# A change to a kernel

A Trainium2 kernel in Tile. Each change is traced through the code before it is run; then its result is given, and at the end why.

## The inputs

From the reference program:

~~~python
D_MODEL = 1024
BATCH = 1
SEQ = 1024
DEPTH = 1
DEC_BATCH = 8
DEC_SEQ = 8
PAST_LEN = 1024
PAGE_SIZE = 128
N_META = 16
ATTN_HEADS = 4
HEAD_DIM = 64
V_DIM = 2 * HEAD_DIM
ATTN_WIDTH = ATTN_HEADS * V_DIM
CONV_WIDTH = D_MODEL - ATTN_WIDTH
QK_COLS = ATTN_HEADS * 2 * HEAD_DIM
IN_COLS = 2 * QK_COLS + ATTN_WIDTH + 3 * CONV_WIDTH
CONV_K = 3
D_FF = 2816
Q_BLOCK = 128
RMS_EPS = 1e-6
SUBLN_EPS = 1e-5
NEG_INF = -1e30
kernel_name = "hymba_diffattn_shortconv_macaron_step"
_drawn_inputs = setup_inputs
def setup_inputs(seed: int = 0) -> dict:
    key = jax.random.key(seed)
    ks = jax.random.split(key, 32)
    n_pages = PAST_LEN // PAGE_SIZE
    n_used = DEC_BATCH * n_pages
    n_pool = n_used + n_used // 4
    f32 = jnp.float32
    def nrm(k, shape, scale):
        return jax.random.normal(k, shape, f32) * scale
    def gain(k):
        return 1.0 + nrm(k, (DEPTH, D_MODEL), 0.05)
    page_table = jax.random.permutation(ks[0], n_pool)[:n_used].reshape(DEC_BATCH, n_pages).astype(jnp.int32)
    return {
        "x_prompt": nrm(ks[1], (BATCH, SEQ, D_MODEL), 1.0),
        "x_sample": nrm(ks[2], (DEC_BATCH, DEC_SEQ, D_MODEL), 1.0),
        "cache_k": nrm(ks[3], (DEPTH, n_pool, PAGE_SIZE, ATTN_HEADS, 2, HEAD_DIM), 1.0),
        "cache_v": nrm(ks[4], (DEPTH, n_pool, PAGE_SIZE, ATTN_HEADS, V_DIM), 1.0),
        "state_conv": nrm(ks[5], (DEPTH, DEC_BATCH, CONV_K - 1, CONV_WIDTH), 1.0),
        "page_table": page_table,
        "meta_tokens": nrm(ks[6], (N_META, D_MODEL), 1.0),
        "ffn1_pre_g": gain(ks[7]),
        "ffn1_w_gate": nrm(ks[8], (DEPTH, D_MODEL, D_FF), D_MODEL ** -0.5),
        "ffn1_w_up": nrm(ks[9], (DEPTH, D_MODEL, D_FF), D_MODEL ** -0.5),
        "ffn1_w_down": nrm(ks[10], (DEPTH, D_FF, D_MODEL), D_FF ** -0.5),
        "ffn1_post_g": gain(ks[11]),
        "mix_pre_g": gain(ks[12]),
        "w_in": nrm(ks[13], (DEPTH, D_MODEL, IN_COLS), D_MODEL ** -0.5),
        "lambda_q1": nrm(ks[14], (DEPTH, HEAD_DIM), 0.1),
        "lambda_k1": nrm(ks[15], (DEPTH, HEAD_DIM), 0.1),
        "lambda_q2": nrm(ks[16], (DEPTH, HEAD_DIM), 0.1),
        "lambda_k2": nrm(ks[17], (DEPTH, HEAD_DIM), 0.1),
        "subln_g": 1.0 + nrm(ks[18], (DEPTH, V_DIM), 0.05),
        "conv_w": nrm(ks[19], (DEPTH, CONV_K, CONV_WIDTH), CONV_K ** -0.5),
        "w_out": nrm(ks[20], (DEPTH, D_MODEL, D_MODEL), D_MODEL ** -0.5),
        "mix_post_g": gain(ks[21]),
        "ffn2_pre_g": gain(ks[22]),
        "ffn2_w_gate": nrm(ks[23], (DEPTH, D_MODEL, D_FF), D_MODEL ** -0.5),
        "ffn2_w_up": nrm(ks[24], (DEPTH, D_MODEL, D_FF), D_MODEL ** -0.5),
        "ffn2_w_down": nrm(ks[25], (DEPTH, D_FF, D_MODEL), D_FF ** -0.5),
        "ffn2_post_g": gain(ks[26]),
    }
def setup_inputs(seed=0):
    import zlib
    import numpy as np
    out = dict(_drawn_inputs(seed))
    spreads = {}
    factors = {'lambda_q1': 8.0, 'subln_g': 2.692, 'ffn2_post_g': 3.556}
    for name, (base, spread) in spreads.items():
        noise = np.random.default_rng([zlib.crc32(name.encode()), seed]).standard_normal(out[name].shape)
        drawn = base * np.exp(spread * noise) if base else spread * noise
        out[name] = __import__('jax').numpy.asarray(drawn.astype(out[name].dtype))
    for name, factor in factors.items():
        out[name] = (out[name] * factor).astype(out[name].dtype)
    return out
~~~

## The kernel

This version passes the check below. Parts that the changes do not touch are left out, as marked.

~~~python
import math
from contextlib import ExitStack
import concourse.bass as bass
import concourse.tile as tile
from concourse import mybir
from concourse._compat import with_exitstack
F32 = mybir.dt.float32
F32R = mybir.dt.float32r
I32 = mybir.dt.int32
AF = mybir.ActivationFunctionType
ALU = mybir.AluOpType
AX = mybir.AxisListType
P = 128
D = 1024
C = D // P
N_META, SEQ = 16, 1024
TP = N_META + SEQ
DB, DT = 8, 8
TS = DB * DT
T = TP + TS
TG = [(0, 384), (384, 768), (768, 1104)]
H, DH, DV = 4, 64, 128
# ... lines 23 to 25 left out
PAGE, NPG = 128, 8
LAMBDA_INIT = 0.8 - 0.6 * math.exp(-0.0)
RMS_EPS, SUBLN_EPS = 1e-6, 1e-5
BW = 1104
# ... lines 30 to 32 left out
def hybrid_step(ctx: ExitStack, tc: tile.TileContext, ins, outs, n_pool, stop=None):
    nc = tc.nc
    pool = lambda name, bufs, space=None: ctx.enter_context(
        tc.tile_pool(name=name, bufs=bufs, **({"space": space} if space else {})))
    const = pool("const", 1)
    tmp = pool("tmp", 3)
# ... lines 39 to 53 stand in the diff
        uid[0] += 1
        return f"{s}_{uid[0]}"
# ... lines 56 to 65 stand in the diff
    onesD = cst[:, K_OND:K_OND + P]
    onesV = cst[:, K_ONV:K_ONV + P]
    gains = const.tile([P, 6, C], F32, name="gains")
    sync.dma_start(gains, ins["gains"])
    misc = const.tile([P, 13], F32, name="misc")
    sync.dma_start(misc, ins["misc"])
    lamv = tmp.tile([P, 4, DH], F32, tag="q", name="lamv", bufs=1)
    sync.dma_start(lamv, ins["lams"].to_broadcast([P, 4, DH]))
    pt = const.tile([1, DB * NPG], I32, name="pt")
    sync.dma_start(pt, ins["page_table"])
    G_F1PRE, G_F1POST, G_MPRE, G_MPOST, G_F2PRE, G_F2POST = range(6)
    for g in (G_F1POST, G_F2POST):
        nc.vector.tensor_scalar(gains[:, g, :], gains[:, g, :], 0.5, None, op0=ALU.mult)
    one = const.tile([1, 1], F32, name="one")
    nc.vector.memset(one, 1.0)
    sub_g = const.tile([P, 1], F32, name="sub_g")
    nc.vector.tensor_scalar(sub_g, misc[:, 12:13], 1.0 - LAMBDA_INIT, None, op0=ALU.mult)
    eps_r = const.tile([P, 1], F32, name="eps_r")
    nc.vector.memset(eps_r, RMS_EPS)
    eps_s = const.tile([P, 1], F32, name="eps_s")
    nc.vector.memset(eps_s, SUBLN_EPS)
    lt = tmp.tile([P, 2, DH], F32, tag="r", name="lt", bufs=2)
    nc.vector.tensor_tensor(lt, lamv[:, 0::2, :], lamv[:, 1::2, :], op=ALU.mult)
    ls = const.tile([P, 2], F32, name="ls")
    nc.vector.tensor_reduce(ls, lt, op=ALU.add, axis=AX.X)
    nc.scalar.activation(ls, ls, AF.Exp)
    lr = const.tile([P, 2], F32, name="lr")
    nc.vector.memset(lr[:, 0:1], 1.0)
    nc.vector.scalar_tensor_tensor(lr[:, 1:2], ls[:, 1:2], -LAMBDA_INIT, ls[:, 0:1],
                                   op0=ALU.add, op1=ALU.subtract)
    sgn = const.tile([P, 1], F32, name="sgn")
    nc.vector.scalar_tensor_tensor(sgn, cst[:, K_SGN + 1:K_SGN + 2], lr[:, 1:2],
                                   cst[:, K_SGN:K_SGN + 1], op0=ALU.mult, op1=ALU.add)
    x_spill = [dram.tile([P, C, b - a], F32, name=f"x_spill{i}") for i, (a, b) in enumerate(TG)]
    x_mid = [dram.tile([P, C, b - a], F32, name=f"x_mid{i}") for i, (a, b) in enumerate(TG)]
# ... lines 101 to 107 stand in the diff
        low_on.tensor_tensor(lo, raw, hi.bitcast(F32), op=ALU.subtract)
        return hi, lo
    def three(ps, lh, ll, rh, rl, first, last):
        nc.tensor.matmul(ps, lh, rh, start=first, stop=False)
        nc.tensor.matmul(ps, lh, rl, start=False, stop=False)
        nc.tensor.matmul(ps, ll, rh, start=False, stop=last)
# ... lines 114 to 120 stand in the diff
        nc.scalar.activation(q, ss_ps, AF.Ln, bias=eps_t)
# ... lines 122 to 129 stand in the diff
            nc.scalar.activation(ss, src, AF.Square)
        else:
            s = temp("sq", n)
            nc.scalar.activation(s, src, AF.Square)
            on.tensor_tensor(ss, ss, s, op=ALU.add)
    def mean_r(r, ss, n):
        ps = bank("st")[:, :n]
        nc.tensor.matmul(ps, onesD, ss, start=True, stop=True)
        return rsqrt(r, ps, n, eps_r, RMS_EPS)
    def norm_r(i, ss):
        n = TG[i][1] - TG[i][0]
        return mean_r(const.tile([P, n], F32, tag=f"R{i}", name=nm("R"), bufs=1), ss, n)
    def act_tiles(i):
        n = TG[i][1] - TG[i][0]
        return (act.tile([P, C, n], F32R, tag=f"ah{i}", name=nm("ah")),
                act.tile([P, C, n], F32R, tag=f"al{i}", name=nm("al")))
    def y_tile(i):
        return yp.tile([P, C, TG[i][1] - TG[i][0]], F32, tag=f"y{i}", name=nm("y"))
    def split_gain(ah, al, x, c, g):
        gc = gains[:, g, c:c + 1]
        nc.scalar.activation(ah[:, c, :], x, AF.Copy, scale=gc)
        nc.vector.scalar_tensor_tensor(al[:, c, :], x, gc, ah[:, c, :].bitcast(F32), op0=ALU.mult, op1=ALU.subtract)
    def junction(i, y, ss, res, g_post, g_pre, dst):
        n = TG[i][1] - TG[i][0]
        xs = []
        for c in range(C):
            xr = temp("xr", n)
            sync.dma_start(xr, res[:, c, :])
            xs.append(xr)
        r = mean_r(temp("r", n), ss, n)
        if g_pre is not None:
            ss2 = temp("ss", n)
            ah, al = act_tiles(i)
# ... lines 163 to 169 stand in the diff
            elif c % 2:
                sync.dma_start(dst[:, c - 1:c + 1, :], y[:, c - 1:c + 1, :])
        if g_pre is None:
            yield None
        else:
            sync.dma_start(dst, y)
            yield ah, al
            yield norm_r(i, ss2)
    class Inputs:
        def __init__(self):
            self.of = [None] * 3
        def __getitem__(self, i):
            return self.of[i]
        def halves(self, i, gen):
# ... lines 184 to 208 stand in the diff
            last = b == len(BLOCKS) - 1
# ... lines 210 to 233 stand in the diff
                t0, t1 = TG[i]
                ps = bank("dn")[:, :t1 - t0]
                s = slice(d * P, (d + 1) * P)
                for f in fs:
                    three(ps, wd[f][0][:, s], wd[f][1][:, s], hid[f][0][:, t0:t1], hid[f][1][:, t0:t1],
                          f == fs[0], f == fs[-1])
                if b == 0:
                    nc.scalar.activation(ys[i][:, d, :], ps, AF.Copy)
                else:
                    nc.vector.tensor_tensor(ys[i][:, d, :], ys[i][:, d, :], ps, op=ALU.add)
# ... lines 244 to 258 stand in the diff
                    for i in range(3):
                        down(i, d)
                        down(i, d + 1)
# ... lines 262 to 275 stand in the diff
                for d in range(C):
                    down(i, d)
                    sq_add(ss, ys[i][:, d, :], d == 0, n, nc.vector)
                gens.append(junction(i, ys[i], ss, res[i], g_post, g_pre, dst[i]))
            for i in range(3):
                if fetch:
                    part(first, second, nxt, gens, i)
                else:
                    first(i)
                    second(i)
                    next(gens[i])
        return nxt, gens, pre
    fetch_ffn = lambda w: lambda: [split_unit(w[0, x], nc.gpsimd) for x in range(2)]
    pre = fetch_ffn(ins["w1_gu"])()
    def enter(i):
        n = TG[i][1] - TG[i][0]
        x = y_tile(i)
        ah, al = act_tiles(i)
        ss = temp("ss", n)
        for c in range(C):
            sync.dma_start(x[:, c, :], ins[f"x{i}"][:, c, :])
            split_gain(ah, al, x[:, c, :], c, G_F1PRE)
            sq_add(ss, x[:, c, :], c == 0, n, nc.gpsimd)
        yield ah, al
        yield norm_r(i, ss)
    a, gens = Inputs(), [enter(i) for i in range(3)]
# ... lines 302 to 328 stand in the diff
            for m in range(2):
                r = slice(m * DH, (m + 1) * DH)
                nc.vector.tensor_copy(qs[r, u, :, m * 8:m * 8 + 8], x[r, TP:T].rearrange("p (b q) -> p b q", b=DB))
        else:
            nc.vector.tensor_copy(ks[:, u - 4, :], x[:, T - 80:T])
            sync.dma_start(outs["k_t"][u - 4], x[:, :T])
    def load_qk(h, new):
        q1, kh, kl = [], [], []
        for m in range(2):
            raws = []
            for u in (h, 4 + h):
                raw = raw_tile(TP)
                for half in range(2):
                    sync.dma_start(raw[half * DH:(half + 1) * DH, :], qk_spill[u, m * DH:(m + 1) * DH, :])
                raws.append(raw)
            q = new()
            nc.scalar.activation(q, raws[0], AF.Copy)
            nc.gpsimd.tensor_tensor(q[DH:P, :], raws[0][DH:P, :], q[DH:P, :].bitcast(F32), op=ALU.subtract)
            k_, l_ = new(), new()
            nc.scalar.activation(k_, raws[1], AF.Copy)
            nc.gpsimd.tensor_tensor(l_, raws[1], k_.bitcast(F32), op=ALU.subtract)
            q1.append(q)
            kh.append(k_)
            kl.append(l_)
        return q1, (kh, kl)
    vt = [yp.tile([P, n, 512], F32R, tag=f"y{i}", name=f"vt{i}") for i, n in enumerate((6, 6, 5))]
    v_low8 = const.tile([P, 512], F32R, name="v_low8")
    v_new = const.tile([P, 512], F32, name="v_new")
    def v_of(j, low):
        x = 2 * j + low
        return v_low8 if x == 17 else vt[x // 6][:, x % 6, :]
    def v_proj():
        units = [split_unit(w_in[8 + u], nc.gpsimd) for u in range(4)]
        for j in range(9):
            t0, t1 = j * P, min((j + 1) * P, T)
            i = t0 // 384
            n = t1 - t0
            o = t0 - TG[i][0]
            ps = bank("mm")[:n]
            for c in range(C):
                wh, wl = units[c // 2]
                s = slice((c % 2) * 512, (c % 2) * 512 + 512)
                xh, xl = a[i][0][:, c, o:o + n], a[i][1][:, c, o:o + n]
                nc.tensor.matmul(ps, xh, wh[:, s], start=(c == 0), stop=False)
                nc.tensor.matmul(ps, xh, wl[:, s], start=False, stop=False)
                nc.tensor.matmul(ps, xl, wh[:, s], start=False, stop=(c == C - 1))
            v = v_new if j == 8 else work()[:, :512]
            rt = bank("dn")
            nc.tensor.matmul(rt[:n, 0:1], a[i][2][0:1, o:o + n], one, start=True, stop=True)
            rc = small.tile([P, 1], F32, tag="rc", name=nm("rc"))
            nc.vector.tensor_copy(rc[:n], rt[:n, 0:1])
            nc.scalar.activation(v[:n], ps, AF.Copy, scale=rc[:n])
            sync.dma_start(outs["v"][t0:t1, :], v[:n])
            vh, vl = v_of(j, 0)[:n], v_of(j, 1)[:n]
            nc.vector.tensor_copy(vh, v[:n])
            nc.gpsimd.tensor_tensor(vl, v[:n], vh.bitcast(F32), op=ALU.subtract)
    def conv_chunk(j):
        rc, rh, rb = proj(16 + j), proj(20 + j), proj(12 + j)
        u = work()
# ... lines 388 to 394 stand in the diff
            t0, t1 = prompt_part(i)
            n = t1 - t0
            pc = rc(i)
            R = a[i][2]
            cs = temp("xr", T1 - T0)
            nc.scalar.activation(cs, pc, AF.Copy)
            nc.gpsimd.tensor_tensor(cs, cs, R, op=ALU.mult)
            ph = rh(i)
            nc.vector.tensor_tensor(cs, cs, ph, op=ALU.mult)
            nc.gpsimd.tensor_tensor(u[:, 2 + t0:2 + t1], cs[:, :n], R[:, :n], op=ALU.mult)
            y = temp("ss", T1 - T0)
            nc.vector.tensor_scalar(y[:, :n], u[:, t0:t1], taps[0], None, op0=ALU.mult)
            for t in (1, 2):
                nc.vector.scalar_tensor_tensor(y[:, :n], u[:, t0 + t:t1 + t], taps[t], y[:, :n], op0=ALU.mult, op1=ALU.add)
            if i == 2:
                v3 = lambda ap: ap.rearrange("p (b q) -> p b q", b=DB)
                nc.vector.tensor_tensor(us[:, :, 2:10], v3(cs[:, n:n + TS]), v3(R[:, n:n + TS]), op=ALU.mult)
                yy = v3(y[:, n:n + TS])
                nc.vector.tensor_scalar(yy, us[:, :, 0:8], taps[0], None, op0=ALU.mult)
# ... lines 414 to 421 stand in the diff
        sq = temp("sq", n)
# ... lines 423 to 429 stand in the diff
    def prompt_jobs(h, qk):
        he = slice(h * DV, (h + 1) * DV)
        pairs = {}
        def scores(qi):
            (q1, (kh, kl)) = qk[h]
            rows = N_META if qi == 0 else P
            q0 = 0 if qi == 0 else N_META + (qi - 1) * P
# ... lines 437 to 443 stand in the diff
                    k0, k1 = cuts[x], cuts[x + 1]
                    ps = bank("qk")[:rows, :k1 - k0]
                    lt = q1[m][:, q0:q0 + rows]
                    nc.tensor.matmul(ps, lt, kh[m][:, k0:k1], start=True, stop=False)
                    nc.tensor.matmul(ps, lt, kl[m][:, k0:k1], start=False, stop=True)
                    if x == npc - 1:
                        if qi == 0:
# ... lines 451 to 455 left out
                    nc.vector.tensor_tensor_reduce(p[m][:rows, k0:k1], ps, mk, scale=DH ** -0.5, scalar=-3e38,
                                                   op0=ALU.add, op1=ALU.max, accum_out=mx[:rows, m, x:x + 1])
            return rows, nk, npc, p, mx
        def weights(got):
            rows, nk, npc, p, mx = got
            nm_ = small.tile([P, 2], F32, tag="nm", name=nm("nm"))
            nc.vector.tensor_reduce(nm_[:rows], mx[:rows, :, :npc], op=ALU.max, axis=AX.X, negate=True)
            sm = small.tile([P, 2], F32, tag="sm", name=nm("sm"))
# ... lines 464 to 467 left out
            nc.vector.tensor_tensor(sm[:rows], sm[:rows], lr[:rows], op=ALU.mult)
            nc.gpsimd.tensor_scalar(p[1][:rows, :nk], p[1][:rows, :nk], sm[:rows, 1:2], 1.0, op0=ALU.mult, op1=ALU.mult)
            nc.vector.scalar_tensor_tensor(p[0][:rows, :nk], p[0][:rows, :nk], sm[:rows, 0:1], p[1][:rows, :nk],
                                           op0=ALU.mult, op1=ALU.add)
            return p[0]
# ... lines 473 to 479 stand in the diff
            pairs[pr] = tiles
            zero = lambda ap: nc.gpsimd.memset(ap.bitcast(F32), 0.0)
            for x in (0, 2):
                zero(tiles[qa // 2][:, x + qa % 2, lead:lead + P])
                zero(tiles[qb // 2][:N_META, x + qb % 2, lead:lead + P])
                if pr == 0:
                    zero(tiles[0][:, x:x + 2, 0:lead])
                    zero(tiles[1][:N_META, x, 0:lead])
            return tiles
        def flip(aw, qi):
            pr = max(qi - 1, 0) // 2
            rows = N_META if qi == 0 else P
            if qi == 0 or (qi % 2 and pr):
                halves(pr)
            tiles = pairs[pr]
            off = 0 if qi == 0 else (N_META if pr == 0 else 0) + (qi - 1) % 2 * P
            def out(ps, j0, n, kr):
                for j in range(j0, j0 + n, 2):
# ... lines 498 to 501 left out
                    nc.scalar.activation(dh, src, AF.Copy)
                    nc.vector.tensor_tensor(dl, src, dh.bitcast(F32), op=ALU.subtract)
            for j0 in range(0, qi, 4):
                js = range(j0, min(j0 + 4, qi))
                ps = bank("fl")
# ... lines 507 to 510 left out
            ps = bank("fl")
            nc.tensor.transpose(ps[:N_META, :rows], aw[:rows, qi * P:qi * P + N_META], ident[:rows, :rows])
            t = tiles[qi // 2]
            dh, dl = t[:N_META, qi % 2, off:off + rows], t[:N_META, 2 + qi % 2, off:off + rows]
            nc.scalar.activation(dh, ps[:N_META, :rows], AF.Copy)
            nc.vector.tensor_tensor(dl, ps[:N_META, :rows], dh.bitcast(F32), op=ALU.subtract)
            if qi and qi % 2 == 0:
                w = 272 if pr == 0 else 256
                po = bank("po")[:, :w]
                for j in range(qi + 1):
                    t, jj = tiles[j // 2], j % 2
                    kr = N_META if j == qi else P
                    three(po, v_of(j, 0)[:kr, he], v_of(j, 1)[:kr, he], t[:kr, jj, :w], t[:kr, 2 + jj, :w],
                          j == 0, j == qi)
                c0 = 0 if pr == 0 else N_META + pr * 256
# ... lines 526 to 542 stand in the diff
                n = 512 if x < 2 else 80
                if x < 2:
                    for g in range(4):
                        for h in range(H):
                            nc.tensor.matmul(ps[32 * h:32 * h + 32, g * P:(g + 1) * P], qs[:, h, b, :],
                                             kt[4 * x + g][:, h * P:(h + 1) * P],
                                             start=True, stop=True, tile_position=(0, 32 * h))
                    mk = cst[:, K_MASK:K_MASK + 1].to_broadcast([P, n])
                else:
                    for h in range(H):
                        nc.tensor.matmul(ps[32 * h:32 * h + 32, :80], qs[:, h, b, :], ks[:, h, :],
                                         start=True, stop=True, tile_position=(0, 32 * h))
# ... lines 555 to 561 stand in the diff
            nm_ = small.tile([P, 2], F32, tag="nm", name=nm("nm"))
            nc.vector.tensor_reduce(nm_[:, 0:1], mx[:, 0, :3], op=ALU.max, axis=AX.X, negate=True)
            sm = small.tile([P, 2], F32, tag="sm", name=nm("sm"))
            nc.scalar.activation(p[:, :1104], p[:, :1104], AF.Exp, bias=nm_[:, 0:1], accum_out=sm[:, 0:1])
            nc.vector.reciprocal(sm[:, 0:1], sm[:, 0:1])
            nc.vector.tensor_tensor(sm[:, 0:1], sm[:, 0:1], sgn, op=ALU.mult)
            comb = small.tile([P, 32], F32, tag="comb", name=nm("comb"), bufs=2)
            nc.vector.tensor_scalar(comb, cst[:, K_E:K_E + 32], sm[:, 0:1], None, op0=ALU.mult)
            ps = bank("sa")
# ... lines 571 to 577 stand in the diff
        def values(at):
            pv = bank("sa")
            for r in range(2):
                for g in range(4):
                    j = 4 * r + g
# ... lines 583 to 589 stand in the diff
            ps = bank("sa")
            for h in range(H):
                nc.tensor.matmul(ps[:, h * 8:h * 8 + 8], ob[:, h * DV:(h + 1) * DV], cst[:, K_SEL + 8 * h:K_SEL + 8 * h + 8],
                                 start=True, stop=True)
            nc.vector.tensor_copy(o_s[:, :, b, :], ps[:, :32].rearrange("p (h q) -> p h q", h=H))
            if b == DB - 1:
# ... lines 596 to 678 stand in the diff
    ins = {k: nc.dram_tensor(f"in_{k}", v.shape, mybir.dt.from_np(v.dtype), kind="ExternalInput").ap()
           for k, v in arrays.items()}
    shapes = {"k_t": (H, P, T), "v": (T, 512), "conv_p": (4, P, 2), "conv_s": (4, P, DB, 2)}
    shapes |= {f"y{i}": (P, C, b - a) for i, (a, b) in enumerate(TG)}
    outs = {k: nc.dram_tensor(f"out_{k}", s, F32, kind="ExternalOutput").ap() for k, s in shapes.items()}
    with tile.TileContext(nc, schedule_with_timeline_sim=True) as tc:
        hybrid_step(tc, ins, outs, n_pool)
    return nc
def _lay_out(np, i):
    f = np.float32
    g = lambda a: np.ascontiguousarray(a)
    x = np.concatenate([i["meta_tokens"], i["x_prompt"][0], i["x_sample"].reshape(TS, D)], 0)
    xt = x.T.reshape(C, P, T).transpose(1, 0, 2)
    a = {f"x{n}": g(xt[:, :, t0:t1]) for n, (t0, t1) in enumerate(TG)}
    cols = lambda w: w.reshape(C, P, -1, P).transpose(2, 1, 0, 3).reshape(-1, P, 1024)
# ... lines 694 to 696 left out
    w = i["w_in"][0]
    v = w[:, 1024:1536].reshape(4, 2, P, 512).transpose(0, 2, 1, 3).reshape(4, P, 1024)
    a["w_in"] = g(np.concatenate([cols(w[:, :1024]), v, cols(w[:, 1536:])], 0))
    a["w_out"] = g(cols(i["w_out"][0]))
    a["gains"] = g(np.stack([i[k][0].reshape(C, P).T for k in
# ... lines 702 to 705 left out
    a["page_table"] = g(i["page_table"].reshape(1, DB * NPG))
    n_pool = i["cache_k"].shape[1]
    a["cache_k"] = g(i["cache_k"][0].reshape(n_pool, PAGE, H, P).transpose(0, 3, 2, 1).reshape(n_pool, P, 512))
    a["cache_v"] = g(i["cache_v"][0].reshape(n_pool, PAGE, 512))
# ... lines 710 to 731 left out
def kernel(**inputs):
# ... lines 733 to 739 left out
    kt = g("k_t").transpose(2, 0, 1).reshape(T, H, 2, DH)
    v = g("v").reshape(T, H, DV)
    cp = g("conv_p").transpose(2, 0, 1).reshape(2, 512)
    cs = g("conv_s").transpose(2, 3, 0, 1).reshape(DB, 2, 512)
# ... lines 744 to 747 left out
~~~

## The check

Each version is built for the chip and then run in the instruction-level simulator with its race detector on. The run must end, and the outputs must be finite and agree with the reference within bounds. A version can fail by a data race, a semaphore race, a deadlock, NaN or inf, wrong values, a read of memory that it has not written, or a refusal by the build. The simulator fills memory that was never written with NaN and refuses most reads of bytes that still belong to an earlier tile. Tile gives a tile its slot at its first write; tiles of one tag take their slots in the order in which the code first writes them, while other ready work may be reordered; a deadlock over slots is found when the kernel is built.

## Change 1, to the kernel above

~~~diff
--- before.py
+++ after.py
@@ -39,15 +39,21 @@
     small = pool("small", 3)
     yp = pool("yp", 1)
     hs = pool("hs", 5)
+    rawp = pool("raw", 2)
     dram = pool("dram", 1, bass.MemoryType.DRAM)
-    def phase(name):
-        guards = [tc.tile_pool(name=name, bufs=1, reuse_waits="tile"),
-                  tc.tile_pool(name=name + "_ps", bufs=1, space=bass.MemoryType.PSUM, reuse_waits="tile")]
-        return guards, *[g.__enter__() for g in guards]
-    def leave(guards):
-        for g in reversed(guards):
+    def enter_pool(name, space=bass.MemoryType.SB):
+        guard = tc.tile_pool(name=name, bufs=1, space=space, reuse_waits="tile")
+        return guard, guard.__enter__()
+    def enter_psum(name, **banks):
+        guard, p = enter_pool(name, bass.MemoryType.PSUM)
+        return guard, (p, banks)
+    def leave(*guards):
+        for g in guards:
             g.__exit__(None, None, None)
-    guards, act, psum = phase("in")
+    FFN_BANKS = {"mm": 4, "dn": 3, "st": 1}
+    ps_guard, psum = enter_psum("ps_in", **FFN_BANKS)
+    act_guard, act = enter_pool("act_in")
+    w_guard, wp = enter_pool("w_in")
     sync = nc.sync
     uid = [0]
     def nm(s):
@@ -56,10 +62,13 @@
     def work(dt=F32):
         return hs.tile([P, BW], dt, tag="hs", name=nm("w"))
     def raw_tile(n=1024):
-        return act.tile([P, n], F32, tag="raw", name=nm("raw"), bufs=2)
-    BANKS = {"mm": 4, "dn": 3, "st": 1, "qk": 3, "fl": 2, "po": 2, "sa": 1}
+        return rawp.tile([P, TP], F32, tag="raw", name=nm("raw"))[:, :n]
+    W_BUFS = [8]
+    def w_tile():
+        return wp.tile([P, 1024], F32R, tag="w", name=nm("w"), bufs=W_BUFS[0])
     def bank(tag):
-        return psum.tile([P, 512], F32, tag=tag, name=nm(tag), bufs=BANKS[tag])
+        p, banks = psum
+        return p.tile([P, 512], F32, tag=tag, name=nm(tag), bufs=banks[tag])
     cst = const.tile([P, K_W], F32, name="cst")
     sync.dma_start(cst, ins["consts"])
     ident = cst[:, K_ID:K_ID + P]
@@ -101,7 +110,7 @@
     qk_spill = dram.tile([8, P, TP], F32, name="qk_spill")
     oc_spill = dram.tile([8, P, T], F32, name="oc_spill")
     def split_unit(src, low_on, view=None):
-        hi, lo = [act.tile([P, 1024], F32R, tag="w", name=nm("w"), bufs=8) for _ in range(2)]
+        hi, lo = w_tile(), w_tile()
         raw = raw_tile()
         sync.dma_start(raw, src)
         nc.scalar.activation(hi, raw, AF.Copy)
@@ -114,7 +123,7 @@
     TMP = {"q": 1, "r": 2, "sq": 2, "ss": 3, "xr": 3}
     def temp(tag, n):
         return tmp.tile([P, 384], F32, tag=tag, name=nm(tag), bufs=TMP[tag])[:, :n]
-    def rsqrt(r, ss_ps, n, eps_t, eps, load=True):
+    def rsqrt(r, ss_ps, n, eps_t, eps, load=True, on=nc.vector):
         q = temp("q", n)
         if load:
             tc.keep_in_program_order(nc.scalar.preload_act_table_set("natural_log_exp_and_others"))
@@ -122,8 +131,8 @@
         nc.scalar.activation(r, q, AF.Exp, scale=-0.5)
         nc.scalar.activation(q, r, AF.Square)
         nc.vector.scalar_tensor_tensor(q, ss_ps, eps, q, op0=ALU.add, op1=ALU.mult)
-        nc.gpsimd.tensor_scalar(q, q, -0.5, 1.5, op0=ALU.mult, op1=ALU.add)
-        nc.gpsimd.tensor_tensor(r, r, q, op=ALU.mult)
+        on.tensor_scalar(q, q, -0.5, 1.5, op0=ALU.mult, op1=ALU.add)
+        on.tensor_tensor(r, r, q, op=ALU.mult)
         return r
     def sq_add(ss, src, first, n, on):
         if first:
@@ -163,7 +172,7 @@
         for c in range(C):
             x = y[:, c, :]
             nc.vector.scalar_tensor_tensor(x, x, gains[:, g_post, c:c + 1], r, op0=ALU.mult, op1=ALU.mult)
-            (nc.gpsimd if g_pre is not None or c % 2 else nc.vector).tensor_tensor(x, x, xs[c], op=ALU.add)
+            (nc.gpsimd if g_pre is not None or c % 4 else nc.vector).tensor_tensor(x, x, xs[c], op=ALU.add)
             if g_pre is not None:
                 split_gain(ah, al, x, c, g_pre)
                 sq_add(ss2, x, c == 0, n, nc.vector if c % 2 else nc.gpsimd)
@@ -184,25 +193,31 @@
             self.of[i] = next(gen)
         def rms(self, i, gen):
             self.of[i] += (next(gen),)
-    def meet(a, gens, run, units):
-        u0, u1 = units
-        run(0, u0)
+    def products(i, ws):
+        ps = [bank("mm")[:, :TG[i][1] - TG[i][0]] for _ in ws]
+        for c in range(C):
+            s = slice(c * P, (c + 1) * P)
+            for p_, w in zip(ps, ws):
+                three(p_, w[0][:, s], w[1][:, s], a[i][0][:, c, :], a[i][1][:, c, :], c == 0, c == C - 1)
+        return ps
+    def meet(gens, run, n):
+        run(0, [0])
+        a.halves(2, gens[2])
         a.rms(1, gens[1])
-        run(0, u1)
-        a.halves(2, gens[2])
-        run(1, u0)
-        run(1, u1)
+        run(0, [1])
+        run(1, [0, 1])
+        for i in range(2):
+            run(i, range(2, n))
         a.rms(2, gens[2])
-        run(2, u0)
-        run(2, u1)
-    def part(first, second, a, gens, i):
+        run(2, range(n))
+    def part(first, second, nxt, gens, i):
         first(i)
         if i:
-            a.halves(i - 1, gens[i - 1])
+            nxt.halves(i - 1, gens[i - 1])
         if i == 2:
-            a.rms(0, gens[0])
+            nxt.rms(0, gens[0])
         second(i)
-    def ffn(a, gens, pre, w_gu, w_dn, g_post, g_pre, res, dst, fetch):
+    def ffn(gens, pre, w_gu, w_dn, g_post, g_pre, res, dst, fetch):
         ys = [y_tile(i) for i in range(3)]
         f0 = 0
         for b, nb in enumerate(BLOCKS):
@@ -210,24 +225,18 @@
             fs = range(f0, f0 + nb)
             f0 += nb
             gu, sg, wd = {}, {}, {}
-            hid = {f: (work(F32R), work(F32R)) for f in fs}
-            def product(i, w):
-                ps = bank("mm")[:, :TG[i][1] - TG[i][0]]
-                for c in range(C):
-                    s = slice(c * P, (c + 1) * P)
-                    three(ps, w[0][:, s], w[1][:, s], a[i][0][:, c, :], a[i][1][:, c, :], c == 0, c == C - 1)
-                return ps
-            def gate(i, f, w):
+            hid = {}
+            def gate(i, f, pg):
                 t0, t1 = TG[i]
                 g = sg[f][:, t0:t1]
-                nc.vector.tensor_tensor(g, product(i, w), a[i][2], op=ALU.mult)
+                nc.vector.tensor_tensor(g, pg, a[i][2], op=ALU.mult)
                 nc.scalar.activation(g, g, AF.Silu)
                 nc.gpsimd.tensor_tensor(g, g, a[i][2], op=ALU.mult)
-            def up(i, f, w):
+            def up(i, f, pu):
                 t0, t1 = TG[i]
                 v = sg[f][:, t0:t1]
                 hh, hl = hid[f][0][:, t0:t1], hid[f][1][:, t0:t1]
-                nc.vector.tensor_tensor(v, v, product(i, w), op=ALU.mult)
+                nc.vector.tensor_tensor(v, v, pu, op=ALU.mult)
                 nc.scalar.activation(hh, v, AF.Copy)
                 nc.vector.tensor_tensor(hl, v, hh.bitcast(F32), op=ALU.subtract)
             def down(i, d):
@@ -244,15 +253,25 @@
             def w_down(f):
                 wd[f] = split_unit(w_dn[f * P:(f + 1) * P, :], nc.vector)
             if not last:
-                for f in fs:
-                    sg[f] = work()
-                    if f == 0:
-                        meet(a, gens, lambda i, u: (up if u else gate)(i, 0, pre[u]), (0, 1))
-                    else:
-                        for x, run in ((0, gate), (1, up)):
-                            w = split_unit(w_gu[f, x], nc.gpsimd)
-                            for i in range(3):
-                                run(i, f, w)
+                todo = [(f, x) for f in fs for x in range(2)]
+                if b == 0:
+                    head, todo = todo[:3], todo[3:]
+                    hid[0] = work(F32R), work(F32R)
+                    sg[0], sg[1] = work(), work()
+                    pre += [split_unit(w_gu[f, x], nc.gpsimd) for f, x in head[2:]]
+                    def run(i, us):
+                        for u, ps in zip(us, products(i, [pre[u] for u in us])):
+                            f, x = head[u]
+                            (gate, up)[x](i, f, ps)
+                    meet(gens, run, 3)
+                for f, x in todo:
+                    w = split_unit(w_gu[f, x], nc.gpsimd)
+                    if f not in sg:
+                        sg[f] = work()
+                    if x and f not in hid:
+                        hid[f] = work(F32R), work(F32R)
+                    for i in range(3):
+                        (gate, up)[x](i, f, products(i, [w])[0])
                 for f in fs:
                     w_down(f)
                 for d in range(0, C, 2):
@@ -262,14 +281,15 @@
                 continue
             for f in fs:
                 sg[f] = work()
+                hid[f] = work(F32R), work(F32R)
                 gu[f] = [split_unit(w_gu[f, x], nc.gpsimd) for x in range(2)]
                 w_down(f)
             pre = fetch() if fetch else None
             nxt, gens = Inputs(), []
             def first(i):
                 for f in fs:
-                    gate(i, f, gu[f][0])
-                    up(i, f, gu[f][1])
+                    gate(i, f, products(i, [gu[f][0]])[0])
+                    up(i, f, products(i, [gu[f][1]])[0])
             def second(i):
                 n = TG[i][1] - TG[i][0]
                 ss = temp("ss", n)
@@ -302,27 +322,20 @@
     a.halves(0, gens[0])
     a.halves(1, gens[1])
     a.rms(0, gens[0])
-    a, gens, pre = ffn(a, gens, pre, ins["w1_gu"], ins["w1_dn"], G_F1POST, G_MPRE,
+    a, gens, pre = ffn(gens, pre, ins["w1_gu"], ins["w1_dn"], G_F1POST, G_MPRE,
                        [ins[f"x{i}"] for i in range(3)], x_spill,
                        lambda: [split_unit(ins["w_in"][u], nc.gpsimd) for u in range(2)])
     w_in = ins["w_in"]
     qs = const.tile([P, H, DB, 32], F32, name="qs")
     nc.gpsimd.memset(qs, 0.0)
     ks = const.tile([P, H, 80], F32, name="ks")
-    def proj(u, w=None):
-        wh, wl = w or split_unit(w_in[u], nc.gpsimd)
-        def run(i):
-            t0, t1 = TG[i]
-            ps = bank("mm")[:, :t1 - t0]
-            for c in range(C):
-                s = slice(c * P, (c + 1) * P)
-                three(ps, wh[:, s], wl[:, s], a[i][0][:, c, :], a[i][1][:, c, :], c == 0, c == C - 1)
-            return ps
-        return run
+    def proj(u):
+        w = split_unit(w_in[u], nc.gpsimd)
+        return lambda i: products(i, [w])[0]
     def prompt_part(i):
         return TG[i][0], min(TG[i][1], TP)
-    def qk_part(i, x, run):
-        nc.vector.tensor_tensor(x[:, TG[i][0]:TG[i][1]], run(i), a[i][2], op=ALU.mult)
+    def qk_part(i, x, ps):
+        nc.vector.tensor_tensor(x[:, TG[i][0]:TG[i][1]], ps, a[i][2], op=ALU.mult)
     def qk_store(u, x):
         sync.dma_start(qk_spill[u], x[:, :TP])
         if u < 4:
@@ -388,7 +401,6 @@
         us = tmp.tile([P, DB, 10], F32, tag="us", name=nm("us"), bufs=1)
         nc.gpsimd.memset(u[:, 0:2], 0.0)
         sync.dma_start(us[:, :, 0:2], ins["state"][j])
-        co = work()
         taps = [misc[:, j * 3 + t:j * 3 + t + 1] for t in range(3)]
         for i in range(3):
             T0, T1 = TG[i]
@@ -414,8 +426,9 @@
                 for t in (1, 2):
                     nc.vector.scalar_tensor_tensor(yy, us[:, :, t:t + 8], taps[t], yy, op0=ALU.mult, op1=ALU.add)
             nc.gpsimd.tensor_tensor(y, y, R, op=ALU.mult)
-            nc.vector.tensor_tensor(co[:, T0:T1], y, rb(i), op=ALU.mult)
-        sync.dma_start(oc_spill[4 + j], co[:, :T])
+            co = temp("xr", T1 - T0)
+            nc.vector.tensor_tensor(co, y, rb(i), op=ALU.mult)
+            sync.dma_start(oc_spill[4 + j][:, T0:T1], co)
         sync.dma_start(outs["conv_p"][j], u[:, TP:TP + 2])
         sync.dma_start(outs["conv_s"][j], us[:, :, 8:10])
     def sub_norm(po, n, dst):
@@ -423,7 +436,7 @@
         nc.scalar.activation(sq, po, AF.Square)
         ps = bank("po")[:, :n]
         nc.tensor.matmul(ps, onesV, sq, start=True, stop=True)
-        r = rsqrt(temp("r", n), ps, n, eps_s, SUBLN_EPS, load=False)
+        r = rsqrt(temp("r", n), ps, n, eps_s, SUBLN_EPS, load=False, on=nc.gpsimd)
         o = temp("xr", n)
         nc.vector.scalar_tensor_tensor(o, po, sub_g, r, op0=ALU.mult, op1=ALU.mult)
         sync.dma_start(dst, o)
@@ -437,7 +450,7 @@
             nk = N_META + qi * P
             npc = -(-nk // 512)
             cuts = [(nk * x // npc) // 16 * 16 for x in range(npc)] + [nk]
-            p = [act.tile([P, TP], F32, tag="p", name=nm("p"), bufs=4) for _ in range(2)]
+            p = [act.tile([P, TP], F32, tag="p", name=nm("p"), bufs=8) for _ in range(2)]
             mx = small.tile([P, 2, 4], F32, tag="mx", name=nm("mx"), bufs=4)
             for m in range(2):
                 for x in range(npc):
@@ -473,7 +486,7 @@
         def halves(pr):
             qa, qb = 2 * pr + 1, 2 * pr + 2
             lead = N_META if pr == 0 else 0
-            new = lambda: act.tile([P, 1088], F32R, tag="at", name=nm("at"), bufs=5)
+            new = lambda: act.tile([P, 1088], F32R, tag="at", name=nm("at"), bufs=7)
             if h and pr % 2:
                 new = lambda: work(F32R)[:, :1088]
             tiles = [new().rearrange("p (j q) -> p j q", j=4) for _ in range(-(-(qb + 1) // 2))]
@@ -526,17 +539,17 @@
                 sub_norm(po, w, oc_spill[h][:, c0:c0 + w])
         return [(lambda _, qi=qi: scores(qi), weights, lambda aw, qi=qi: flip(aw, qi)) for qi in range(9)]
     def page(b, g, cache, tag, bufs):
-        t = act.tile([P, 512], F32, tag=tag, name=nm(tag), bufs=bufs)
+        t = wp.tile([P, 512], F32, tag=tag, name=nm(tag), bufs=bufs)
         idx = t[0:1, 0:1].bitcast(I32)
-        nc.vector.tensor_copy(idx, pt[0:1, b * NPG + g:b * NPG + g + 1])
+        nc.gpsimd.tensor_copy(idx, pt[0:1, b * NPG + g:b * NPG + g + 1])
         pg = sync.value_load(idx, min_val=0, max_val=n_pool - 1)
         sync.dma_start(t, cache[bass.ds(pg, 1)].rearrange("o p f -> (o p) f"))
         return t
     def sample_jobs(b):
         vt = []
         def scores(_):
-            kt = [page(b, g, ins["cache_k"], "kp", 4) for g in range(NPG)]
-            p = act.tile([P, BW], F32, tag="sp", name=nm("sp"), bufs=1)
+            kt = [page(b, g, ins["cache_k"], "kp", 2) for g in range(NPG)]
+            p = work()
             mx = small.tile([P, 2, 4], F32, tag="mx", name=nm("mx"), bufs=4)
             for x in range(3):
                 ps = bank("sa")
@@ -555,7 +568,7 @@
                     mk = cst[:, K_MNEW + b * 80:K_MNEW + b * 80 + 80]
                 nc.vector.tensor_tensor_reduce(p[:, 512 * x:512 * x + n], ps[:, :n], mk, scale=DH ** -0.5, scalar=-3e38,
                                                op0=ALU.add, op1=ALU.max, accum_out=mx[:, 0, x:x + 1])
-            vt.extend(page(b, g, ins["cache_v"], "vp", 8) for g in range(NPG))
+            vt.extend(page(b, g, ins["cache_v"], "vp", 5) for g in range(NPG))
             return p, mx
         def weights(got):
             p, mx = got
@@ -571,7 +584,7 @@
             for j in range(9):
                 kr = P if j < 8 else 80
                 nc.tensor.matmul(ps[:kr, 32 * j:32 * j + 32], p[:, P * j:P * j + kr], comb, start=True, stop=True)
-            at = act.tile([P, 9, 32], F32, tag="sat", name=nm("sat"), bufs=1)
+            at = wp.tile([P, 9, 32], F32, tag="sat", name=nm("sat"), bufs=1)
             nc.vector.tensor_copy(at[:, 0:8, :], ps[:, 0:256].rearrange("p (j q) -> p j q", q=32))
             nc.vector.tensor_copy(at[:80, 8, :], ps[:80, 256:288])
             return at
@@ -583,7 +596,7 @@
                     nc.tensor.matmul(pv[32 * g:32 * g + 32, :], at[:, j, :], vt[j],
                                      start=(r == 0), stop=(r == 1 and g > 0), tile_position=(0, 32 * g))
             nc.tensor.matmul(pv[0:32, :], at[:80, 8, :], v_new[:80, :], start=False, stop=True, tile_position=(0, 0))
-            ob = act.tile([P, 512], F32, tag="sob", name=nm("sob"), bufs=1)
+            ob = work()[:, :512]
             nc.scalar.activation(ob, pv, AF.Copy)
             return ob
         def gather(ob):
@@ -596,83 +609,97 @@
                 sub_norm(o_s.rearrange("p h b q -> p (h b q)"), 256,
                          oc_spill[0:4, :, TP:T].rearrange("h p t -> p h t"))
         return [scores, weights, values, gather]
-    x2, run2 = [work(), work()], [proj(u, pre[u]) for u in range(2)]
-    meet(a, gens, lambda i, u: qk_part(i, x2[u], run2[u]), (0, 1))
+    xq = [work() for _ in range(4)]
+    pre += [split_unit(w_in[u], nc.gpsimd) for u in (2, 3)]
+    def run(i, us):
+        for u, ps in zip(us, products(i, [pre[u] for u in us])):
+            qk_part(i, xq[u], ps)
+    meet(gens, run, 4)
     for u in range(8):
-        x = x2[u] if u < 2 else work()
-        if u >= 2:
-            run = proj(u)
+        if u >= 4:
+            xq.append(work())
+            get = proj(u)
             for i in range(3):
-                qk_part(i, x, run)
-        qk_store(u, x)
+                qk_part(i, xq[u], get(i))
+        qk_store(u, xq[u])
     v_proj()
-    for j in range(4):
-        conv_chunk(j)
-    leave(guards)
-    guards, act, psum = phase("mix")
-    new_qk = lambda: act.tile([P, TP], F32R, tag="qk", name=nm("qk"), bufs=8)
-    places = [work] * 5 + [lambda dt: new_qk()]
-    qk = {0: load_qk(0, lambda: places.pop(0)(F32R)[:, :TP])}
+    leave(w_guard, ps_guard)
+    ps_guard, psum = enter_psum("ps_conv", mm=4, sa=2, po=2)
+    w_guard, wp = enter_pool("w_conv")
+    W_BUFS[0] = 4
     tc.keep_in_program_order(nc.scalar.preload_act_table_set("natural_log_exp_and_others"))
-    o_s = temp("ss", 256).rearrange("p (h b q) -> p h b q", h=H, b=DB)
-    jobs = {}
-    for h in range(H):
-        for qi, job in enumerate(prompt_jobs(h, qk)):
-            jobs.setdefault(9 * h + qi, []).append(job)
-    for b in range(DB):
-        jobs.setdefault(1 + 3 * b, []).append(sample_jobs(b))
-    running, step = [], 0
-    while running or jobs:
-        for h in range(1, H):
-            if step == 9 * h - 5:
-                qk[h] = load_qk(h, new_qk)
+    o_s = const.tile([P, 256], F32, name="o_s").rearrange("p (h b q) -> p h b q", h=H, b=DB)
+    running, todo = [], [sample_jobs(b) for b in range(DB)]
+    def advance(running, new):
         nxt = []
-        for job, got in running + [(j, None) for j in jobs.pop(step, [])]:
+        for job, got in running + [(j, None) for j in new]:
             got = job[0](got)
             if job[1:]:
                 nxt.append((job[1:], got))
-        running = nxt
-        step += 1
-    leave(guards)
-    guards, act, psum = phase("out")
+        return nxt
+    for j in range(4):
+        for _ in range(2):
+            running = advance(running, [todo.pop(0)])
+            running = advance(running, [])
+        conv_chunk(j)
+    while running:
+        running = advance(running, [])
+    leave(w_guard, act_guard, ps_guard)
+    ps_guard, psum = enter_psum("ps_mix", qk=4, fl=2, po=2)
+    act_guard, act = enter_pool("mix")
+    new_qk = lambda: act.tile([P, TP], F32R, tag="qk", name=nm("qk"), bufs=9)
+    places = [work] * 5 + [lambda dt: new_qk()]
+    qk = {0: load_qk(0, lambda: places.pop(0)(F32R)[:, :TP])}
+    jobs = [job for h in range(H) for job in prompt_jobs(h, qk)]
+    for step, job in enumerate(jobs):
+        if step % 9 == 4 and step // 9 + 1 < H:
+            qk[step // 9 + 1] = load_qk(step // 9 + 1, new_qk)
+        running = advance(running, [job])
+    while running:
+        running = advance(running, [])
+    leave(act_guard, ps_guard)
+    ps_guard, psum = enter_psum("ps_out", **FFN_BANKS)
+    act_guard, act = enter_pool("act_out")
+    w_guard, wp = enter_pool("w_out")
+    W_BUFS[0] = 8
     order = [4, 5, 6, 7, 0, 1, 2, 3]
-    ma = []
-    for i, (t0, t1) in enumerate(TG):
-        ah, al = act_tiles(i)
-        for k in order:
-            raw = raw_tile()[:, :t1 - t0]
-            sync.dma_start(raw, oc_spill[k][:, t0:t1])
-            nc.scalar.activation(ah[:, k, :], raw, AF.Copy)
-            nc.vector.tensor_tensor(al[:, k, :], raw, ah[:, k, :].bitcast(F32), op=ALU.subtract)
-        ma.append((ah, al))
+    ma = [act_tiles(i) for i in range(3)]
+    for k in order:
+        raw = work()
+        sync.dma_start(raw, oc_spill[k])
+        for i, (t0, t1) in enumerate(TG):
+            hi, lo = ma[i][0][:, k, :], ma[i][1][:, k, :]
+            nc.scalar.activation(hi, raw[:, t0:t1], AF.Copy)
+            nc.vector.tensor_tensor(lo, raw[:, t0:t1], hi.bitcast(F32), op=ALU.subtract)
     ys = [y_tile(i) for i in range(3)]
     ss = [temp("ss", b - a_) for a_, b in TG]
-    def out_proj(i, d, w):
+    def out_proj(i, ds, ws):
         n = TG[i][1] - TG[i][0]
-        ps = bank("mm")[:, :n]
+        ps = [bank("mm")[:, :n] for _ in ds]
         for x, k in enumerate(order):
             s = slice(k * P, (k + 1) * P)
-            three(ps, w[0][:, s], w[1][:, s], ma[i][0][:, k, :], ma[i][1][:, k, :], x == 0, x == C - 1)
-        nc.scalar.activation(ys[i][:, d, :], ps, AF.Copy)
-        sq_add(ss[i], ys[i][:, d, :], d == 0, n, nc.vector)
-    for d in range(4):
-        w = split_unit(ins["w_out"][d], nc.gpsimd)
+            for p_, w in zip(ps, ws):
+                three(p_, w[0][:, s], w[1][:, s], ma[i][0][:, k, :], ma[i][1][:, k, :], x == 0, x == C - 1)
+        for d, p_ in zip(ds, ps):
+            nc.scalar.activation(ys[i][:, d, :], p_, AF.Copy)
+            sq_add(ss[i], ys[i][:, d, :], d == 0, n, nc.vector)
+    w_out = lambda ds: [split_unit(ins["w_out"][d], nc.gpsimd) for d in ds]
+    for ds in ([0, 1], [2, 3], [4]):
+        ws = w_out(ds)
         for i in range(3):
-            out_proj(i, d, w)
-    wo = {d: split_unit(ins["w_out"][d], nc.gpsimd) for d in range(4, C)}
+            out_proj(i, ds, ws)
+    wo = w_out([5, 6, 7])
     pre = fetch_ffn(ins["w2_gu"])()
     a, gens = Inputs(), []
     def first(i):
-        for d in (4, 5):
-            out_proj(i, d, wo[d])
+        out_proj(i, [5], wo[:1])
     def second(i):
-        for d in (6, 7):
-            out_proj(i, d, wo[d])
+        out_proj(i, [6, 7], wo[1:])
         gens.append(junction(i, ys[i], ss[i], x_spill[i], G_MPOST, G_F2PRE, x_mid[i]))
     for i in range(3):
         part(first, second, a, gens, i)
-    ffn(a, gens, pre, ins["w2_gu"], ins["w2_dn"], G_F2POST, None, x_mid, [outs[f"y{i}"] for i in range(3)], None)
-    leave(guards)
+    ffn(gens, pre, ins["w2_gu"], ins["w2_dn"], G_F2POST, None, x_mid, [outs[f"y{i}"] for i in range(3)], None)
+    leave(w_guard, act_guard, ps_guard)
 def _launch(arrays, n_pool):
     import concourse.bacc as bacc
     nc = bacc.Bacc("TRN2", target_bir_lowering=False, num_devices=1)
~~~

### Trace

1. Hunks in order.
- Pools: `rawp` (2 buffers); `act`, `wp` and PSUM open separately; `bank` takes its counts per phase.
- `raw_tile` moves to `rawp`, width TP; `w_tile` takes `bufs=W_BUFS[0]`; `split_unit` uses it.
- `rsqrt` gains `on`; the junction add moves engines for some c.
- `products`, `meet`, `part`; `ffn` runs three head units and makes `hid` lazily.
- `proj` and `qk_part` are rewritten; conv `co` becomes a temp of tag "xr"; `sub_norm` passes gpsimd.
- Bufs: "p" 8, "at" 7, "kp" 2, "vp" 5; "sat" in `wp`; sample `p` and `ob` come from `work()`.
- Driver: four q units meet, sample jobs interleave with `conv_chunk`, `W_BUFS[0] = 4` for conv, a new mix loop, "qk" 9, paired out projection.

2. Pool lifetimes. Opening order is ps_in, act_in, w_in. `leave(w_guard, ps_guard)` exits w_in, the top SBUF pool, then the PSUM pool; act_in stays for conv, which reads `a[i]`. The next exit is `leave(w_guard, act_guard, ps_guard)`, again top first within SBUF. PSUM sums: 4+3+1=8; conv 4+2+2=8; mix 4+2+2=8. Each tag used within a phase is present: conv uses mm, sa and po (po through `sub_norm` at b=7). That closes.

3. SBUF growth in bytes per partition. Old mix `act`: qk 8·4160=33280, p 4·4160=16640, at 5·4352=21760, raw 8192, kp 8192, vp 16384, sp 4416, sat 1152, sob 2048: 112064. New input phase: ah and al 2·8·1104·4=70656, w 8·4096=32768, raw 8320: 111744, plus 1024 for `o_s` in const: 112768. New mix: 9·4160+8·4160+7·4352=101184, plus 8320 and 1024: 110528. Growth of the peak is 704 bytes. The whole total cannot be formed, since K_W is in omitted lines. No refusal is shown.

4. Which inputs do `meet` and `products` read? Both close over `a` of `hybrid_step`. Within `ffn` the name stays bound to the old Inputs until the return, and `part` fills `nxt`. `gens[i]` for i=0,1 has yielded halves before `meet`; `meet` takes halves(2), rms(1), rms(2) before the runs that need them. `run(0, [0])` needs `a[0][2]`, given by `rms(0)`. Closed.

5. Head of `ffn`, b=0. Head units are (0,0), (0,1), (1,0): 6 w tiles of 8. hs tiles written: sg0, hid0 hi and lo, sg1: 4 of 5. For (1,1), hid1 hi takes the fifth and lo waits for sg0, whose last read is up(2,0), earlier work with no need of hid1. This assumes the first block has at least two tiles; BLOCKS is left out. No cycle is visible.

6. Meeting of the q projections: `pre` grows to four units, 8 w tiles of 8; `xq` is 4 hs tiles of 5. u=4 takes the fifth, and the earlier ones free by their `qk_store`. `v_proj` holds `units` of 4, again 8 of 8, still with W_BUFS 8. Closed.

7. Sample jobs. "kp" 2: pages are consumed g by g, page 2 needing only page 0's four matmuls; bank "sa" for x=0 holds them all. "vp" 5: pages 0 to 4 fill the slots, page 5 waits for the `values` matmul of j=0. That matmul needs `at`, which needs `p`, from kp pages only, and a "sa" bank; the sa tiles before `pv` are drained by vector copies. Page 5 is then read by j=5 after j=0, so the slots advance. The gpsimd copy writing `idx` is an SBUF copy, legal there. No cycle from this by itself.

8. Conv weights. Before the conv loop stands `W_BUFS[0] = 4`, and `w_guard, wp = enter_pool("w_conv")` is fresh, so tag "w" has 4 slots. `conv_chunk(0)` begins with `rc, rh, rb = proj(16 + j), proj(20 + j), proj(12 + j)`. Each `proj` calls `split_unit`, with `hi, lo = w_tile(), w_tile()`, both written there. Tiles in order: rc hi, rc lo, rh hi, rh lo fill slots 1 to 4; rb hi is the fifth and rb lo the sixth.

9. Can rb hi get a slot? rc hi must be released first. Its readers are `products(i, [w])` in `pc = rc(i)` for i=0, 1 and 2, so release follows the matmuls of rc(2). Is rc(2) able to run before rb(0)? Its bank comes from `bank("mm")`. The order of mm first writes is rc(0), rh(0), rb(0), rc(1), rh(1), rb(1), rc(2). First writes of one tag keep code order, so rc(1)'s bank cannot be taken before rb(0)'s first matmul. That matmul reads rb hi, which has no slot.

10. The cycle: rb hi's first write waits for rc hi's release; the release waits for rc(2); rc(2)'s bank waits for rb(0)'s; rb(0) waits for rb hi. Could free mm banks help? There are 4, and rc(0), rh(0) use two, but the obstacle is the order, not the count. Tag "xr" gives a second link: `co` of i=0, fed by `rb(i)`, is first written before `cs` of i=1. Could rh be released instead? Its last reader is rh(2), behind the same order. In the earlier code tag "w" had 8 slots, which held these 6 tiles.

11. Remaining: `conv_chunk` writes `co` in three pieces covering T columns, and the out phase reads `oc_spill[k]`, [P, 1104], into a BW-wide work tile: shapes agree. Mix loads: 9 "qk" slots and the prefetch at step%9==4 come after the conv phase and cannot be reached first. The out phase sets W_BUFS back to 8; wo holds 6 tiles and pre's second unit waits for the d=5 unit, freed by `first(2)`, so no cycle there.

12. Weighing. The SBUF total and BLOCKS are unseen, with no fault shown. The four-slot "w" tag against six weight tiles live through the conv loop closes on itself on every schedule that keeps first-write order, and is found when slots are assigned at the build, before any value is computed. The forecast is a deadlock over slots in `conv_chunk`.

Verdict before the run: it deadlocks (chance of passing: 4 in 100).

### Result

The version deadlocked.

~~~text
DeadlockException: Deadlock detected!
Tile us_1081_9427 (needed by I-9429, InstDMACopy from kernel.py::403) is waiting for a slot of tag 'us' of pool 'tmp' (bufs=1); all of that tag's slots are held by us_994_8585.
Tile raw_1076_9416 (needed by I-9417, InstDMACopy from kernel.py::115) is waiting for a slot of tag 'raw' of pool 'raw' (bufs=2); all of that tag's slots are held by raw_1073_9410, raw_992_8580.
Tile w_990_8578 (needed by I-8582, InstActivation from kernel.py::116) is waiting for a slot of tag 'w' of pool 'w_conv' (bufs=4); all of that tag's slots are held by w_984_8566, w_985_8567, w_987_8572, w_988_8573.
If the tiles on a line above must be live at the same time, raise bufs= for their tag or give some of them another tag.
  line 763, in kernel: nc = _launch(arrays, n_pool)
  line 711, in _launch: with tile.TileContext(nc, schedule_with_timeline_sim=True) as tc:
~~~

## Trying a fix

Steps 8 to 10 found this fault: w_990 is the rb hi tile, refused because w_984, w_985, w_987 and w_988 fill the four slots of `w_conv`; the raw and us lines follow. The third unit needs two more places; tag "hs" has them, leaving page buffers and space unchanged.

~~~diff
--- before.py
+++ after.py
@@ -110,6 +110,6 @@
     qk_spill = dram.tile([8, P, TP], F32, name="qk_spill")
     oc_spill = dram.tile([8, P, T], F32, name="oc_spill")
-    def split_unit(src, low_on, view=None):
-        hi, lo = w_tile(), w_tile()
+    def split_unit(src, low_on, view=None, new=None):
+        hi, lo = [(new or w_tile)() for _ in range(2)]
         raw = raw_tile()
         sync.dma_start(raw, src)
@@ -330,6 +330,6 @@
     nc.gpsimd.memset(qs, 0.0)
     ks = const.tile([P, H, 80], F32, name="ks")
-    def proj(u):
-        w = split_unit(w_in[u], nc.gpsimd)
+    def proj(u, new=None):
+        w = split_unit(w_in[u], nc.gpsimd, new=new)
         return lambda i: products(i, [w])[0]
     def prompt_part(i):
@@ -397,5 +397,6 @@
             nc.gpsimd.tensor_tensor(vl, v[:n], vh.bitcast(F32), op=ALU.subtract)
     def conv_chunk(j):
-        rc, rh, rb = proj(16 + j), proj(20 + j), proj(12 + j)
+        rc, rh = proj(16 + j), proj(20 + j)
+        rb = proj(12 + j, lambda: work(F32R)[:, :1024])
         u = work()
         us = tmp.tile([P, DB, 10], F32, tag="us", name=nm("us"), bufs=1)
~~~

The rc and rh units fill the four "w" slots; rb hi, rb lo and `u` take three of five "hs" slots. Sample `p` and `ob` tiles written before a chunk are last read before it in code order, so no cycle through "hs" is visible. No pool grows. The risk is a later fault, in the mix or out phase, that this deadlock hid. Chance of passing: 82 in 100.

The patched version passed the check.

The run confirms that giving rb's two tiles "hs" slots breaks the cycle and that no later phase hides another fault from the check; the patched version was not run on a chip. The patch cures the fault and keeps the four "w" slots and the page buffers. It gives up "hs" room: rb's tiles now compete with `u` and the sample jobs' `p` and `ob` tiles for five slots.

## Why change 1 failed

The rule that decides this is stated under The check: a tile takes its slot at its first write, and tiles of one tag are first written in code order. Before the change `split_unit` drew from a "w" tag with `bufs=8` in `act`, room for all the weight tiles of one `conv_chunk`, so its alternating products were harmless.

On a chip. The build stops while the instructions are being ordered, so no program exists and nothing reaches a chip.

The trace in hindsight. The forecast was right, and steps 8 to 10 decided it.

Step 3 is false where it counts the old mix phase as "raw 8192". `load_qk` calls `raw_tile(TP)` there, so the tag takes 2·4160 = 8320 bytes. The old sum is then 112192, not "112064", and the growth to 112768 is 576 bytes, not "704". Its conclusion stands.

Step 7 is false where it says that the sa tiles before `pv` "are drained by vector copies": the score banks of tag "sa" are read by `nc.vector.tensor_tensor_reduce`, while the bank copied into `at` is drained by copies. They are still drained before `pv`.

Step 9 is incomplete where it names the readers of rc hi: the subtraction in `split_unit` that makes rc lo reads it too. The matmuls of rc(2) need rc lo, so they are still the last readers and its conclusion stands.

Step 5 rested on the left-out BLOCKS and step 3 on the left-out K_W. The failing run does not show the later phases to be free of faults. The patched version keeps those phases and grows no pool, and it passed the check.

To carry over. When a change cuts the slots of a tag, count the tiles of that tag that must be live at once, and check whether the last reader of every tile that holds a slot comes, through its data or through the first-write order of any tag, after work that needs the tile still waiting for a slot.
